# A change to a kernel

A Trainium2 kernel in raw Bass. Each change is traced through the code before it is run; then its result is given, and at the end why.

## The inputs

From the reference program:

~~~python
D_MODEL = 1024
BATCH = 1
SEQ = 512
DEPTH = 1
ROPE_THETA = 10000.0
NORM_EPS = 1e-6
Q_BLOCK = 128
DIFF_HEADS = 4
DIFF_HEAD_DIM = 64
DIFF_V_DIM = 2 * DIFF_HEAD_DIM
DIFF_WIDTH = DIFF_HEADS * DIFF_V_DIM
DIFF_QK_COLS = DIFF_HEADS * 2 * DIFF_HEAD_DIM
MLA_HEADS = 4
MLA_NOPE = 128
MLA_ROPE = 64
MLA_V = 128
MLA_Q_RANK = 384
MLA_KV_RANK = 256
MLA_WIDTH = MLA_HEADS * MLA_V
SPLIT_SIZES = (DIFF_QK_COLS, DIFF_QK_COLS, DIFF_WIDTH, DIFF_WIDTH,
               MLA_Q_RANK, MLA_KV_RANK, MLA_ROPE, MLA_WIDTH,
               D_MODEL, D_MODEL)
IN_COLS = sum(SPLIT_SIZES)
GRID_W = 64
CTX_LEN = 256
N_MIXERS = 2
N_HY_LAYERS = (DEPTH + N_MIXERS - 1) // N_MIXERS
N_ML_LAYERS = DEPTH // N_MIXERS
EPS = 1e-6
SHORT_W = 3
HY_EMB_BANDS = 16
HY_EMB_DIM = 1 + 2 * HY_EMB_BANDS
HY_FILTER_WIDTH = 64
HY_MAX_DECAY = math.log(1e-2) / 0.3
HY_MIN_DECAY = math.log(1e-2) / 1.5
ML_INNER = 2 * D_MODEL
ML_HEADS = 4
ML_HEAD_DIM = ML_INNER // ML_HEADS
ML_QKV_BLOCK = 4
def setup_inputs(seed=0):
    out = dict(first_inputs(seed))
    for name, value in second_inputs(seed + 1).items():
        if name != "x":
            out[name + "_2"] = value
    return out
def setup_inputs(seed=0):
    import zlib
    import numpy as np
    out = dict(_drawn_inputs(seed))
    spreads = {}
    factors = {'diff_lambda_q1': 8.0,
     'diff_lambda_k1': 5.835,
     'diff_lambda_q2': 200.0,
     'diff_lambda_k2': 2.683,
     'diff_subln': 4.235,
     'mla_q_norm': 8.0,
     'mla_kv_norm': 8.0,
     'mod_b_2': 3.383,
     'norm_g_2': 8.0,
     'final_g_2': 19.799,
     'hy_b_in_2': 8.0,
     'hy_sc_b_2': 8.0,
     'hy_f_b1_2': 8.0,
     'hy_f_b2_2': 7.698,
     'hy_f_b3_2': 7.082,
     'hy_freq_2': 8.0,
     'hy_b_out_2': 200.0,
     'ffn_conv_b_2': 59.027}
    for name, (base, spread) in spreads.items():
        noise = np.random.default_rng([zlib.crc32(name.encode()), seed]).standard_normal(out[name].shape)
        drawn = base * np.exp(spread * noise) if base else spread * noise
        out[name] = jnp.asarray(drawn.astype(out[name].dtype))
    for name, factor in factors.items():
        out[name] = (out[name] * factor).astype(out[name].dtype)
    return out
~~~

## The kernel

This version passes the check below. Parts that the changes do not touch are left out, as marked.

~~~python
from contextlib import ExitStack
import math
import numpy as np
import concourse.bass as bass
from concourse import mybir
F32 = mybir.dt.float32
BF16 = mybir.dt.bfloat16
F32R = mybir.dt.float32r
I32 = mybir.dt.int32
ALU = mybir.AluOpType
ACT = mybir.ActivationFunctionType
AX = mybir.AxisListType
P = 128
SEQ, D = 512, 1024
TT = SEQ // P
KD = D // P
NORM_EPS = 1e-6
HEADS = 4
HALF = 32
UNITS = 2 * HEADS
# ... lines 21 to 27 left out
ROWS, COLS = SEQ // 64, 64
# ... lines 29 to 33 left out
NF = SEQ // RES
# ... lines 35 to 39 left out
SLOT = 4096
LINE = 128
# ... lines 42 to 54 stand in the diff
PI_3 = float(np.float32(TWO_PI - PI_1 - PI_2))
ROUNDER = 1.5 * 2.0 ** 23
# ... lines 57 to 59 left out
for _name, _n in (("ident", P), ("norm_in", KD), ("norm_g1", KD), ("norm_g2", KD), ("q_norm", KQ), ("kv_norm", KKV),
                  ("hy_b_in", 24), ("hy_sc_w", 72), ("hy_sc_b", 24), ("conv_w", 9 * KF), ("conv_b", KF),
                  ("mod_b", MOD_TILES), ("minus_t", TT), ("f_b", 3), ("freq", 1), ("subln", 1)):
# ... lines 63 to 67 left out
for _name, _n in (("pos_emb", SEQ), ("f_w1", FW), ("f_w2", FW), ("f_w3", 2 * FW)):
# ... lines 69 to 77 left out
(C_DQ, C_DK, C_DV, C_LAT0, C_LAT1, C_DGATE, C_UQ, C_UKV, C_MGATE, C_GD0, C_GD1, C_GM0, C_GM1,
# ... lines 79 to 85 left out
BY_TOKENS = (C_DQ, C_DK, C_DV, C_LAT0, C_LAT1, C_DGATE, C_MGATE, C_WO0, C_WO1, C_HYO, C_HYO + 1)
LAT_W = (Q_RANK + KV_RANK + 2 * HALF) // 2
PIECE = SLOT // 4
NET_AFTER = (2, 4, 7)
PIECES = 4
# ... lines 91 to 97 stand in the diff
        if name not in sems:
            sems[name] = ctx.enter_context(nc.semaphore(name))
        return sems[name]
    with ctx:
# ... lines 102 to 114 left out
        def part(ap):
            pitch, n = ap.ap[0]
            first, column = divmod(ap.offset, pitch)
            a, b, twin = next(x for x in twins[ap.tensor.name] if x[0] <= column < x[1])
            return bass.AP(twin, first * (b - a) + column - a, [[b - a, n]] + [list(x) for x in ap.ap[1:]])
        x_sb = sb_twice("x_sb", [P, TT, D])
        hT = sb_twice("hT", [P, KD, SEQ])
        ring = sb_twice("ring", [P, RING, SLOT])
        mod_g = sb("mod_g", [P, 2, D])
        row = sb_twice("row", [P, D])
# ... lines 125 to 127 left out
        stat = sb("stat", [P, 96])
# ... lines 129 to 131 left out
        modc = sb("modc", [P, MOD_TILES])
        arena = sb_twice("arena", [P, 111 * 256], [(256 * a, 256 * b) for a, b in ((0, 44), (54, 70), (70, 111))])
        bank = [ctx.enter_context(nc.psum_tensor(f"bank{i}", [P, 512], F32))[:, :] for i in range(8)]
        def at(kb, n, tiles=None):
            ap = arena[:, int(kb * 256):int(kb * 256) + n]
            return ap if tiles is None else ap.rearrange("p (a b) -> p a b", a=tiles)
# ... lines 138 to 152 left out
        cqT = at(91, KQ * SEQ, KQ)
        ckv_low = at(89, 4096, KKV)[:, :, 0:SEQ]
        ckvT = at(71, KKV * SEQ, KKV)
        roped = [at(75, 2048, TT), at(83, 2048, TT)]
        kr2 = at(83, TT * P, TT)
        qr = at(85, 1024, TT)
# ... lines 159 to 165 stand in the diff
        probs1 = [at(54, 1280), at(59, 1280)]
        probs2 = at(64, 1280)
# ... lines 168 to 170 left out
        sgd = at(91, KD * SEQ, KD)
        sgm = at(32, KD * SEQ, KD)
        junk = at(54, D)
        x_norm = at(16, TT * D, TT)
        norm_row = at(48, D)
        fout = at(0, 2 * D)
        wout = [at(8, D), at(24, D)]
        wout_high = [at(12, D), at(28, D)]
        abs_sum = [at(70, 512), at(52, 512)]
        deltas = at(58, D)
        bias_row = at(107, D)[0:1, :]
        norm_half = [at(79, 512)[0:1, :], row[0:1, SEQ:D]]
# ... lines 183 to 187 left out
        h3T = row[:, 0:SEQ]
        rope_tmp = row[:, SEQ:D]
        fwd_tab = at(75, 1024, 8)
        inv_tab = at(79, 1024, 8)
# ... lines 192 to 197 left out
        x0c = at(0, KD * SEQ, KD)
# ... lines 199 to 222 left out
        MHALF, ONE, NLAM, RNORM, SUBLN = 64, 68, 69, 78, 86
        def st(c, n=1, parts=P):
            return stat[0:parts, c:c + n]
        def chunk(c):
            return ring[:, slot_of(c), :]
        def chunk_landed(eng, c, more=0):
            i = sum(slot_of(b) == slot_of(c) for b in range(C_DK, c + 1))
            eng.wait_ge(sem(f"chunk_landed{slot_of(c)}"), 16 * i + more)
# ... lines 231 to 240 left out
        FIRST_GATE = len(pieces)
        pieces += [(C_GD0, j, "fill_done", j + 5) for j in range(4)]
        pieces += [((C_GD1, C_GM0, C_GM1)[j // 4], j % 4, "gate_done", j + 1) for j in range(12)]
        FIRST_PD = len(pieces)
# ... lines 245 to 313 left out
        cq_low = chunk(C_UQ)[:, KQ * UQ_W:KQ * UQ_W + KQ * SEQ].rearrange("p (k t) -> p k t", k=KQ)
# ... lines 315 to 322 left out
        def _(sp):
            for m in range(TT):
                sp.dma_start(x_sb[:, m, :], x_d[m * P:(m + 1) * P, :]).then_inc(sem(f"x_in{m}"), 16)
            def load_chunk(c):
                before = [b for b in range(c) if slot_of(b) == slot_of(c)]
                if before:
                    name, count = chunk_used[before[-1]]
                    sp.wait_ge(sem(name), count)
                n = {C_UQ: KQ * UQ_W, C_UKV: KKV * UKV_W}.get(c, SLOT)
# ... lines 332 to 338 stand in the diff
            for c in range(C_DK, C_HYO + 2):
                if c != C_FOUT:
                    load_chunk(c)
                if c == C_WO0:
                    sp.wait_ge(sem("merge_done"), KD)
                    sp.dma_start(fout, stream_d[C_FOUT][:, 0:2 * D]).then_inc(sem("fout_in"), 16)
            for m in range(TT):
                sp.dma_start(x_sb[:, m, :], spill_d[m * P:(m + 1) * P, :]).then_inc(sem(f"x_in{m}"), 16)
            load_chunk(C_UP)
            load_chunk(C_UP + 1)
            with nc.sync.Fori(0, 7, 2) as past:
                for t in range(2):
                    c = C_UP + 2 + t
                    sp.wait_ge(sem("up_done"), 4 * past + 4 * (t + 1))
                    sp.dma_start(chunk(c), stream_d[past + c]).then_inc(sem(f"chunk_landed{slot_of(c)}"), 16)
            for c in range(C_UP + 10, N_CHUNKS):
                load_chunk(c)
            for m in range(TT):
                sp.wait_ge(sem("y_ready"), m + 1)
                sp.dma_start(out_d[m * P:(m + 1) * P, 512:D], out_tok[m][:, 512:D]).then_inc(sem("y_stored"), 16)
            sp.wait_ge(sem("y_stored"), 32 * TT)
        @block.tensor
        def _(pe):
            held = {}
            def take(b, name, count):
                if b in held and held[b] != (name, count):
                    pe.wait_ge(sem(held[b][0]), held[b][1])
                held[b] = (name, count)
# ... lines 367 to 580 left out
            def fill(u, qs=range(PIECES), last=True):
# ... lines 582 to 600 left out
                else:
                    pe.wait_ge(sem("piece_low"), FIRST_GATE + u - 4 + 1)
# ... lines 603 to 606 left out
            def values(u, between=None):
# ... lines 608 to 614 left out
                def weigh(i):
# ... lines 616 to 619 left out
                    product(bank[7][:, i * P:(i + 1) * P],
                            [(pT[i % 2][:, j * P:(j + 1) * P], v[:, j, h * P:(h + 1) * P])
                             for j in range(i + 1)]).then_inc(sem("pv_done"), 1)
# ... lines 623 to 634 left out
            def turn_output(u):
                pe.wait_ge(sem("o_ready"), u + 1)
# ... lines 637 to 689 left out
            for i in range(2 * KD):
                o = ((qT, kT), (qn, dv))[i // KD]
                d = i % KD
                if d == 0:
                    pe.wait_ge(sem("oT_low"), (HEADS, UNITS)[i // KD])
                if i % 2 == 0:
                    pe.wait_ge(sem("piece_low"), FIRST_PD + i // 2 + 1)
# ... lines 697 to 701 left out
            def abs_norm(n):
# ... lines 703 to 705 left out
                nc.tensor.matmul(bank[b][0:1, :], st(ONE), abs_sum[n], start=True, stop=True).then_inc(sem("norm_done"), 1)
# ... lines 707 to 777 left out
            def taps_spectrum(c):
# ... lines 779 to 784 left out
                take(1, "spec_copied", 2 * i + 1)
                transform(1, [table(2)], even, odd)
                take(0, "spec_read", i + 1)
                transform(0, [table(0)], even, odd)
                take(2, "spec_copied", 2 * i + 2)
                transform(2, [table(1), table(3)], even, odd)
                take(3, "spec_read", i + 1)
                transform(3, [table(1), minus_3], odd, even)
            def z_spectrum(c):
                pe.wait_ge(sem("zT_out"), 2 * c + 2)
                z = lambda res: zT[:, res, c * CH:(c + 1) * CH]
                for b, res in ((1, 2), (0, 0), (3, 3), (2, 1)):
                    take(b, "spec_read", Z_SPEC[c] + 1)
                    transform(b, [table(res)], z, z)
            def turn_normed(tag, src, k, banks):
# ... lines 800 to 804 left out
                take(b, f"{tag}_high", k + 1)
                turn(b, [src[:, m, k * P:(k + 1) * P] for m in range(TT)]).then_inc(sem(f"{tag}_turned"), 1)
            pe.wait_ge(sem("tables_in"), 32)
            taps_spectrum(0)
            def second_spectrum():
                pe.wait_ge(sem("n2_full"), KD)
                taps_spectrum(1)
# ... lines 812 to 826 stand in the diff
            first_tiles(FIRST_HYZ, x_low, 4, "hyz_done", "n2", lambda i: ("hyz_conv", i + 1),
# ... lines 828 to 832 left out
            def turn_z(c):
                pe.wait_ge(sem("z_ready"), c + 1)
                take(7, "zT_out", c + 1)
                z = z_buf[c % 2].rearrange("p (m r) -> p r m", r=RES)
                turn(7, [z[:, res, :] for res in range(RES)]).then_inc(sem("z_turned"), 1)
            def inverse(i):
                c, cs = i // 2, slice(i % 2 * P, (i % 2 + 1) * P)
                if i == 0:
                    pe.wait_ge(sem("tables_in"), 48)
                pe.wait_ge(sem("spec_read"), Z_SPEC[c] + 1)
                b = inverse_bank(i)
                take(b, "y_out", i + 1)
                for res in range(RES):
                    ins = product(bank[b][:, res * NF:(res + 1) * NF],
                                  [(uv_block(c, P_BLOCK[res])[:, cs], inv_tab[:, res, :]),
                                   (uv_block(c, Q_BLOCK[res])[:, cs], inv_tab[:, RES + res, :])])
# ... lines 849 to 855 stand in the diff
            for c in (1, 2):
# ... lines 857 to 914 left out
            first = PIECES + 8
# ... lines 916 to 931 left out
        def _(act):
            def wait(name, count):
                act.wait_ge(sem(name), count)
            def copy(out, in_):
                return nc.scalar.activation(out, in_, ACT.Copy)
            def split_high(p, past=0):
                if p < PIECES:
                    wait(f"first_landed{p}", 16)
                else:
                    chunk_landed(act, pieces[p][0], 4 * past)
                if p >= PIECES:
                    name, count = piece_done(p - PIECES)
                    wait(name, 2 * past + count)
                low, high = piece_parts(p)
                copy(part(high), low).then_inc(sem("piece_high"), 1)
            squares = [0]
            def square(x, c, name, i, scratch=junk):
# ... lines 949 to 951 left out
                assert squares[0] == squares_at(name, i)
                nc.scalar.activation(scratch[:, 0:x.shape[1]], x, ACT.Square, accum_out=st(c)).then_inc(sem("squares_done"), 1)
# ... lines 954 to 957 left out
            split_high(0)
            split_high(1)
            for k in range(KD):
                wait("n1_turned", k + 1)
# ... lines 962 to 969 stand in the diff
            def net_out(i):
# ... lines 971 to 984 left out
            def qk_out(i):
                wait("qk_turned", i + 1)
                if i < 4:
                    ins = nc.scalar.activation(qT[:, i, :], bank[i], ACT.Identity, scale=-DIFF_SCALE)
# ... lines 989 to 1016 stand in the diff
            for m in range(TT):
                square(lat[:, m, 0:Q_RANK], SS_L + m, "lat", 2 * m, cqT[:, 0, :])
# ... lines 1019 to 1028 stand in the diff
            dgate_out(0)
            dgate_out(1)
            for i in range(KQ + KKV):
# ... lines 1032 to 1037 left out
                    ins = nc.scalar.activation(part(cqT[:, i, :]), b, ACT.Identity, scale=sm("q_norm", i))
                else:
# ... lines 1040 to 1053 stand in the diff
                if h == 1:
                    for b in range(2):
# ... lines 1056 to 1062 left out
            def exps(u, maps=(0, 1)):
                latent = u >= HEADS
                base = 32 * (u % 2)
                for a in maps[0:1] if latent else maps:
# ... lines 1067 to 1071 left out
                    for i in range(TT):
# ... lines 1073 to 1075 left out
                        nc.scalar.activation(p, bank[b][:, c:c + n], ACT.Exp, bias=sums[:, base + 4 * a + i:base + 4 * a + i + 1],
                                             scale=-1.0,
                                             accum_out=sums[:, base + 8 + 4 * a + i:base + 9 + 4 * a + i]).then_inc(sem("exp_out"), 1)
            def output_squares(u):
# ... lines 1080 to 1083 left out
                for m in range(TT):
                    ins = nc.scalar.activation(o_sq[:, m, :], o[:, m, :], ACT.Square, accum_out=st(c + m))
# ... lines 1086 to 1089 left out
            def probs_out(u):
                for i in range(TT):
                    n = 4 * u + i
                    wait("p_turned", n + 1)
                    if n >= 2:
                        wait("pv_done", n - 1)
                    copy(pT[i % 2][:, 0:(i + 1) * P], bank[5 + i % 2][:, 0:(i + 1) * P]).then_inc(sem("pT_out"), 1)
            def output_out(u):
# ... lines 1098 to 1104 left out
                nc.scalar.activation(kT[:, u, :], bank[6], ACT.Identity, scale=st(SUBLN))
                nc.scalar.activation(part(qT[:, u, :]), bank[6], ACT.Identity, scale=st(SUBLN)).then_inc(sem("oT_out"), 1)
            for m in range(2):
                split_high(FIRST_MGATE + m)
            mv_out(0)
            exps(0, (0,))
            split_high(FIRST_MGATE + 2)
# ... lines 1112 to 1114 left out
            split_high(FIRST_MGATE + 3)
            mv_out(3)
            fill_out(0)
            for u in range(UNITS):
# ... lines 1119 to 1124 stand in the diff
                        output_squares(u)
                for p in GATE_PIECES[u]:
                    split_high(FIRST_GATE + p)
                if u >= 2:
                    output_out(u - 2)
                if u + 1 < UNITS:
                    fill_out(u + 1)
            act.dma_start(early, early_d).then_inc(sem("early_in"), 16)
            split_high(FIRST_GATE + 6)
            split_high(FIRST_GATE + 7)
            for i in range(12):
                if i - 2 in NET_AFTER:
                    net_out(NET_AFTER.index(i - 2))
                split_high(FIRST_GATE + 8 + i)
                wait("gate_done", i + 1)
                dst = sgd[:, 4 + i, :] if i < 4 else sgm[:, i - 4, :]
                nc.scalar.activation(dst, bank[i % 4], ACT.Sigmoid).then_inc(sem("gate_out"), 1)
                if i in (1, 2):
# ... lines 1143 to 1151 stand in the diff
            wait("gate_done", 12)
# ... lines 1153 to 1167 stand in the diff
            for d in range(KD):
                if d < KD - 1:
                    wait("merge_out", KD + d + 1)
                if d == KD - 1:
                    split_high(FIRST_WO + PIECES - 1)
                    wait("merge_out", KD + d + 1)
                copy(part(hT[:, d, :]), sgd[:, d, :]).then_inc(sem("sgd_high"), 1)
                if d in (1, 3, 5):
                    split_high(FIRST_WO + d // 2)
# ... lines 1177 to 1196 left out
            def square_x2(m):
                wait("x2_ready", m + 1)
                act.dma_start(spill_d[m * P:(m + 1) * P, :], x_sb[:, m, :]).then_inc(sem(f"x_in{m}"), 16)
# ... lines 1200 to 1206 left out
            split_high(FIRST_WO + PIECES)
            abs_out(1)
            decay_out(3)
            for p in range(FIRST_WO + PIECES + 1, FIRST_HYZ):
                split_high(p)
# ... lines 1212 to 1220 left out
            split_high(FIRST_HYZ)
            square_x1(TT - 1)
# ... lines 1223 to 1228 stand in the diff
                wait("spec_done", 4 * n + 1)
# ... lines 1230 to 1237 left out
            def high_out(tag, s, banks, ks=range(KD)):
                for k in ks:
                    wait(f"{tag}_turned", k + 1)
                    nc.scalar.activation(part(hT[:, k, :]), bank[banks[k % len(banks)]], ACT.Identity,
                                         scale=modc[:, (2 * s + 1) * KD + k:(2 * s + 1) * KD + k + 1],
                                         bias=modc[:, 2 * s * KD + k:2 * s * KD + k + 1]).then_inc(sem(f"{tag}_high"), 1)
            spec_first(0)
            split_high(FIRST_HYZ + 2)
            spec_second(0)
            split_high(FIRST_HYZ + 3)
# ... lines 1248 to 1257 left out
            def hyz_out(i):
# ... lines 1259 to 1262 left out
                split_high(FIRST_HYZ + PIECES + i)
            def hyx_out(i):
                wait("hyx_done", i + 1)
                hy_out(x0c[:, i, :], hyx_bank(i), i, "hyx_out")
                split_high(FIRST_HYX + PIECES + i)
# ... lines 1268 to 1282 left out
            hyz_out(3)
# ... lines 1284 to 1295 stand in the diff
                z_out(2 * c)
# ... lines 1297 to 1314 left out
            for p in range(FIRST_HYO + PIECES, FIRST_UP):
                split_high(p)
# ... lines 1317 to 1319 left out
            for p in range(FIRST_UP, FIRST_UP + 2):
                split_high(p)
            for m in range(TT):
                wait("hyo_out", TT + m + 1)
                square(x_sb[:, m, 512:D], SS + m, "x3", m)
            act.dma_start(row[:], rows_d[2:3, :].partition_broadcast(P).rearrange("p a d -> p (a d)")).then_inc(sem("row_in"), 16)
            split_high(FIRST_UP + 2)
            split_high(FIRST_UP + 3)
# ... lines 1328 to 1341 left out
            def silu(j, past=0):
                wait("conv_done", past + j)
                c = conv[(j - 1) % 2]
                nc.scalar.activation(c, c, ACT.Silu).then_inc(sem("silu_out"), 1)
# ... lines 1346 to 1355 left out
            for p in range(FIRST_DOWN + 4, len(pieces)):
                split_high(p)
            def store_left(m):
                wait("x_rs", 2 * TT + m + 1)
                nc.scalar.activation(out_tok[m][:, 0:512], out_tok[m][:, 0:512], ACT.Copy, scale=st(RS_L + m)).then_inc(sem("y_left"), 1)
                wait("y_left", m + 1)
                act.dma_start(out_d[m * P:(m + 1) * P, 0:512], out_tok[m][:, 0:512]).then_inc(sem("y_stored"), 16)
# ... lines 1363 to 1365 left out
            for m in range(TT):
                wait("down_out", TT + m + 1)
                square(x_sb[:, m, 512:D], SS_L + m, "x4", m, x4_squares)
# ... lines 1369 to 1372 left out
        def _(pool):
            steps = [0]
            def wait(name, count):
                pool.wait_ge(sem(name), count)
            def link(ins):
                steps[0] += 1
                ins.then_inc(sem("pool_step"), 1)
                pool.wait_ge(sem("pool_step"), steps[0])
            def rsqrt(dst, src, n, width, name):
                link(nc.gpsimd.tensor_scalar(st(dst, n), st(src, n), 1.0 / width, NORM_EPS, ALU.mult, ALU.add))
                nc.gpsimd.tensor_tensor(st(dst, n), st(dst, n), st(MHALF, n), ALU.pow).then_inc(sem(name), 1)
            def mean_left(left, name):
                wait("squares_done", squares_at(name, TT - 1))
                link(nc.gpsimd.tensor_scalar(st(left, TT), st(left, TT), 1.0 / D, NORM_EPS, ALU.mult, ALU.add))
            def rsqrt_sum(dst, src, left, name):
                link(nc.gpsimd.tensor_scalar(st(dst), st(src), 1.0 / D, st(left), ALU.mult, ALU.add))
                nc.gpsimd.tensor_tensor(st(dst), st(dst), st(MHALF), ALU.pow).then_inc(sem(name), 1)
            link(nc.gpsimd.memset(st(MHALF, 4), -0.5))
            nc.gpsimd.memset(st(ONE), 1.0).then_inc(sem("one_ready"), 1)
# ... lines 1392 to 1399 stand in the diff
                rsqrt(RS_L + 4, SS_L + 4, 4, KV_RANK, "roots")
            def head_roots(h):
                wait("o_ss", h + 1)
                rsqrt(RS_H + 4 * (h % 2), SS_H + 4 * (h % 2), 4, P, "roots")
            def subtract(low, high):
                return nc.gpsimd.tensor_tensor(part(low), low, part(high), ALU.subtract)
# ... lines 1406 to 1427 stand in the diff
            def z_product(c):
# ... lines 1429 to 1439 left out
            def sum_wout(n):
                for d, op in ((0, ALU.add), (1, ALU.subtract)):
                    nc.gpsimd.tensor_tensor(wout[n][:, 512 * d:512 * d + 512], fout[:, 512 * n:512 * n + 512],
                                            fout[:, D + 512 * n:D + 512 * n + 512], op).then_inc(sem("wout_sum"), 1)
# ... lines 1444 to 1456 left out
            def root_x1(m):
                wait("squares_done", squares_at("x1", m))
                rsqrt(RS + m, SS + m, 1, D, "x_rs")
# ... lines 1460 to 1516 left out
        def _(dve):
            steps = [0]
            V = nc.vector
            def wait(name, count):
                dve.wait_ge(sem(name), count)
            def link(ins):
                steps[0] += 1
                ins.then_inc(sem("dve_step"), 1)
                dve.wait_ge(sem("dve_step"), steps[0])
# ... lines 1526 to 1539 left out
            for m in range(TT):
                wait("roots", m + 1)
                V.tensor_scalar(x1_norm[:, m, :], x_sb[:, m, :], st(RS + m), None, ALU.mult).then_inc(sem("n1_scaled"), 1)
# ... lines 1543 to 1635 left out
            V.tensor_scalar(st(SUBLN), sm("subln", 0), 1.0 - LAMBDA_INIT, None, ALU.mult).then_inc(sem("subln_ready"), 1)
# ... lines 1637 to 1653 left out
            def combine(u):
# ... lines 1655 to 1657 left out
                if u >= HEADS:
                    for i in range(TT):
                        V.reciprocal(r1[:, i:i + 1], sums[:, base + 8 + i:base + 9 + i]).then_inc(sem("probs_ready"), 1)
                    return
                weighted = sums[:, base + 16:base + 20]
                V.reciprocal(r1, sums[:, base + 8:base + 12])
                link(V.tensor_scalar(weighted, sums[:, base + 8:base + 12], st(NLAM), None, ALU.mult))
                wait("exp_out", exps_before(u + 1))
                link(V.reciprocal(ratio, sums[:, base + 12:base + 16]))
                link(V.tensor_tensor(ratio, ratio, weighted, ALU.mult))
# ... lines 1668 to 1671 left out
            def output(u):
                base = 32 * (u % 2)
                o = o_tok[u % 2]
                wait("pv_done", 4 * u + 4)
# ... lines 1676 to 1679 left out
            def gate_output(u):
                h, o = u % HEADS, o_tok[u % 2]
                wait("o_read", u + 1)
                if u < HEADS:
                    wait("roots", TT + 2 + u + 1)
                    r = st(RS_H + 4 * (u % 2), 4).unsqueeze(2).broadcast_to([P, TT, P])
                    link(V.tensor_tensor(o, o, r, ALU.mult))
# ... lines 1687 to 1691 left out
                V.tensor_tensor(o, o, g[:, :, h * P:(h + 1) * P], ALU.mult).then_inc(sem("o_ready"), 1)
            def split_output(u):
                high, low = ((qn, dv) if u >= HEADS else (qT, kT))
# ... lines 1695 to 1702 stand in the diff
                    c = modc[:, (2 * s + 1) * KD:(2 * s + 2) * KD]
                    ins = V.scalar_tensor_tensor(out=c, in0=c, scalar=1.0, in1=small[:, SMALL[name]], op0=ALU.add, op1=ALU.mult)
                ins.then_inc(sem("modc_ready"), 1)
            wait("lambda_exps", 1)
            link(V.tensor_scalar(st(NLAM), sums[:, 61:62], sums[:, 60:61], LAMBDA_INIT, ALU.subtract, ALU.subtract))
# ... lines 1708 to 1712 left out
            for u in range(UNITS - 1):
# ... lines 1714 to 1716 left out
                for p in GATE_PIECES[u]:
                    split_low(FIRST_GATE + p)
# ... lines 1719 to 1722 left out
            gate_output(UNITS - 2)
            split_output(UNITS - 4)
# ... lines 1725 to 1733 stand in the diff
                    net_layer(NET_AFTER.index(p - FIRST_GATE - 7))
# ... lines 1735 to 1738 left out
            for d in range(KD):
                wait("merge_done", d + 1)
                V.tensor_tensor(sgd[:, d, :], sgd[:, d, :], bank[d], ALU.mult).then_inc(sem("merge_out"), 1)
                if d % 2:
                    split_low(FIRST_PD + 4 + d // 2)
            for d in range(KD):
                wait("merge_done", KD + d + 1)
                wait("merge_out", KD + d)
                link(V.tensor_tensor(bank[d], sgm[:, d, :], bank[d], ALU.mult))
                V.tensor_tensor(sgd[:, d, :], sgd[:, d, :], bank[d], ALU.add).then_inc(sem("merge_out"), 1)
                if d in (3, 5):
# ... lines 1750 to 1755 stand in the diff
                wait("abs_ready", 2 * i + 2)
                ins = V.tensor_tensor(both if t else a, both, abs_tap(i, 1), ALU.max)
                if t:
                    link(ins)
# ... lines 1760 to 1762 left out
            def bias_tap(n):
                s = slice(n * 512, n * 512 + 512)
                wait("norm_done", n + 1)
                V.tensor_copy(norm_half[n], bank[NORM_BANK[n]][0:1, :]).then_inc(sem("norm_read"), 1)
                wait("norm_read", n + 1)
                link(V.tensor_tensor(bias_row[:, s], bias_row[:, s], norm_half[n], ALU.mult))
# ... lines 1769 to 1772 left out
            link(V.tensor_tensor(hy_mid[:], small[:, SMALL["hy_b_in"]],
# ... lines 1774 to 1799 left out
            def scale_n2(m):
                wait("x2_rs", m + 1)
                wait("x2_ready", m + 1)
                V.tensor_scalar(x_norm[:, m, :], x_sb[:, m, :], st(RS2 + m), None, ALU.mult).then_inc(sem("n2_scaled"), 1)
# ... lines 1804 to 1836 left out
            def input_full(tag, s, banks, x, ks=range(KD)):
                for k in ks:
                    wait(f"{tag}_high", k + 1)
                    V.tensor_scalar(x[:, k, :], bank[banks[k % len(banks)]], modc[:, (2 * s + 1) * KD + k:(2 * s + 1) * KD + k + 1],
                                    modc[:, 2 * s * KD + k:2 * s * KD + k + 1], ALU.mult, ALU.add).then_inc(sem(f"{tag}_full"), 1)
# ... lines 1842 to 1881 left out
            def pointwise(c, beside):
# ... lines 1883 to 1904 left out
                first = step(by_first(ma, x, k_ab[:, 0:2, cs]))
# ... lines 1906 to 1918 left out
                first = step(by_first(ma, u, k_cd[:, 0:2, cs]))
# ... lines 1920 to 1950 left out
            def short_conv(out, b, tile):
# ... lines 1952 to 1954 left out
                return V.scalar_tensor_tensor(out=out[:, 0:SEQ - 1], in0=bank[b][:, 1:SEQ], scalar=w(2), in1=out[:, 0:SEQ - 1],
# ... lines 1956 to 1962 left out
            def inverse_out(i):
# ... lines 1964 to 1967 left out
                V.scalar_tensor_tensor(out=x, in0=y, scalar=st(RNORM + i), in1=x, op0=ALU.mult,
# ... lines 1969 to 1986 left out
            hyz_conv(2)
# ... lines 1988 to 1997 stand in the diff
                hyz_conv(4 * c + 4)
                hyz_conv(4 * c + 5)
# ... lines 2000 to 2005 stand in the diff
                    inverse_out(1)
# ... lines 2007 to 2013 left out
            wait("row_in", 16)
            wait("modg_in", 16)
            link(V.tensor_tensor(row[:], row[:], mod_g[:, 0, :], ALU.mult))
            for m in range(TT):
                wait(f"x_in{m}", 64)
                link(V.tensor_tensor(x_sb[:, m, :], x_sb[:, m, :], row[:], ALU.add))
            for i in range(2 * TT + 1):
                if i < 2 * TT:
# ... lines 2022 to 2025 left out
                    link(V.tensor_tensor(t, bank[(i + 4) % 8], mod_g[:, 0, s], ALU.mult))
                    V.tensor_tensor(x_sb[:, m, s], x_sb[:, m, s], t, ALU.add).then_inc(sem("hyo_out"), 1)
                if i > TT:
# ... lines 2029 to 2031 left out
                    V.tensor_scalar(x_norm[:, m, :], x_sb[:, m, :], st(RS + m), None, ALU.mult).then_inc(sem("n3_scaled"), 1)
# ... lines 2033 to 2064 left out
            for i in range(2 * TT + 1):
                if i < 2 * TT:
# ... lines 2067 to 2073 left out
                    wait("row_in", 32)
                    link(V.tensor_tensor(out_tok[m][:, s], x_sb[:, m, s], row[:, s], ALU.mult))
                if i > TT:
                    m = i - TT - 1
                    wait("x_rs", 2 * TT + m + 1)
                    V.tensor_scalar(out_tok[m][:, 512:D], out_tok[m][:, 512:D], st(RS_L + m), None, ALU.mult).then_inc(sem("y_ready"), 1)
# ... lines 2080 to 2101 left out
def kernel(**inputs):
# ... lines 2103 to 2155 left out
    for name, v, n in (("norm_in", a["norm_in"][0], KD), ("norm_g1", a["norm_g_2"][0, 0], KD),
# ... lines 2157 to 2160 left out
                       ("mod_b", a["mod_b_2"][0, by_use], MOD_TILES)):
# ... lines 2162 to 2182 left out
    arrays = {
        "x_in": a["x"][0], "pos_in": np.ascontiguousarray(a["positions"][0].reshape(TT, P).T.astype(np.int32)),
        "weights_in": stream, "mod_w_in": mod, "cond_in": a["c_2"], "small_in": small, "early_in": early,
        "rowed_in": rowed, "masks_in": masks.reshape(P, 2 * P).astype(ml_dtypes.bfloat16),
        "tables_in": _transform_tables(), "deltas_in": deltas, "rows_in": rows,
    }
    arrays = {k: np.ascontiguousarray(v) for k, v in arrays.items()}
    nc = _bacc.Bacc("TRN2", target_bir_lowering=False, num_devices=1)
    args = [nc.dram_tensor(k, v.shape, mybir.dt.from_np(v.dtype), kind="ExternalInput").ap() for k, v in arrays.items()]
# ... lines 2192 to 2197 stand in the diff
~~~

## The check

Each version is built for the chip and then run in the instruction-level simulator with its race detector on. The run must end, and the outputs must be finite and agree with the reference within bounds. A version can fail by a data race, a semaphore race, a deadlock, NaN or inf, wrong values, a read of memory that it has not written, or a refusal by the build. The simulator fills memory that was never written with NaN and refuses most reads of bytes that still belong to an earlier tile. The race detector takes semaphore waits and drains, with what follows from them, as order. Queue order serves between TensorE's matmuls and transposes, except in the row-tile case below; on another engine it does not order a compute instruction's write after an earlier compute instruction's read, whatever the distance. It also counts as data races, when nothing orders them, two engines on one PSUM bank and 32-partition quadrant, reads included; two matmuls from different row tiles of one tiling mode into one bank and quadrant; and two Pool instructions in which different Q7 cores both read or both write the same 16 partitions, the cores being counted from each operand's start partition. A wait on an engine's compute instruction covers its earlier compute instructions. Most reads of SBUF or PSUM bytes last written under another tensor's name are refused, padding included.

## Change 1, to the kernel above

~~~diff
--- before.py
+++ after.py
@@ -42,13 +42,13 @@
 RING = 3
 MASKED = 1e30
 MOD_TILES = 6 * KD
-MOD_BUFFERS = 4
-LATENT_ROOTS_AFTER = 34
+MOD_DVE = 18
+MOD_POOL = MOD_TILES - MOD_DVE
+DVE_LOAD_AFTER = (2, 3, 5, 7, 8, 10, 12, 13, 15, 17, 19, 20, 22, 24, 25, 27)
+MOD_SUMS_AFTER_GATE = (0, 0, 2, 1, 2, 2, 1, 2, 2, 1, 2, 1)
+MOD_SUMS_AFTER_PIECE = (3, 3, 4, 4)
 GATE_PIECES = ((), (), (0,), (1,), (2,), (3,), (4, 5), ())
 UQ_W, UKV_W = 768, 1024
-MOD_BY_PIECE = {4: (0, 0), 5: (0, 0), 6: (0, 3), 7: (3, 7), 8: (7, 8), 9: (8, 10), 10: (10, 12), 11: (12, 15), 12: (15, 16),
-                13: (16, 18), 14: (18, 18), 15: (21, 23), 16: (23, 23), 17: (23, 25), 18: (25, 26), 19: (26, 26),
-                20: (30, 30), 21: (30, 30), 22: (30, 32), 23: (32, 32)}
 TWO_PI = 2.0 * math.pi
 PI_1 = 6.28125
 PI_2 = float(np.float32(np.round((TWO_PI - PI_1) * 2 ** 20) / 2 ** 20))
@@ -91,7 +91,7 @@
 def slot_of(c):
     return RING - 1 if c == C_FOUT else (c if c < C_FOUT else c - 1) % (RING - 1)
 def build_program(nc, x_d, pos_d, stream_d, mod_d, cond_d, small_d, early_d, rowed_d, masks_d,
-                  tables_d, deltas_d, rows_d, spill_d, mod_row_d, out_d):
+                  tables_d, deltas_d, rows_d, spill_d, norm_row_d, mod_row_d, out_d):
     ctx = ExitStack()
     sems = {}
     def sem(name):
@@ -159,7 +159,8 @@
         dgate = at(75, 2048, TT)
         mgate = at(83, 2048, TT)
         cond_row = mod_g[:, 0, :]
-        modw = [at(99, D), at(103, D), at(65, D), mod_g[:, 1, :]]
+        modw_pool = [mod_g[:, 1, :], at(65, D), at(69, D)]
+        modw_dve = [at(75, D), at(79, D)]
         x1_norm = at(75, TT * D, TT)
         rowed = at(107, N_ROWED)
         cos_t, sin_t, nsin_t = (at(109 + 0.5 * i, 128) for i in range(3))
@@ -332,7 +333,6 @@
                 sp.dma_start(chunk(c)[:, 0:n], stream_d[c][:, 0:n]).then_inc(sem(f"chunk_landed{slot_of(c)}"), 16)
             for p in range(PIECES):
                 sp.dma_start(piece_parts(p)[0], stream_d[C_DQ][:, p * PIECE:(p + 1) * PIECE]).then_inc(sem(f"first_landed{p}"), 16)
-            sp.dma_start(cond_row, cond_d.partition_broadcast(P).rearrange("p a d -> p (a d)")).then_inc(sem("cond_in"), 16)
             sp.dma_start(rowed, rowed_d).then_inc(sem("constants_in"), 16)
             sp.dma_start(pos_sb[:], pos_d).then_inc(sem("constants_in"), 16)
             sp.dma_start(masks[:], masks_d.rearrange("p (a b) -> p a b", a=2)).then_inc(sem("constants_in"), 16)
@@ -812,15 +812,6 @@
                 abs_norm(1)
             def turn_n2(k):
                 turn_normed("n2", x_norm, k, N2_BANKS)
-            def norms_by_channel():
-                pe.wait_ge(sem("norm_read"), 2)
-                take(2, "rnorm_read", 1)
-                for n in range(2):
-                    for c in range(4):
-                        j = 4 * n + c
-                        ins = nc.tensor.matmul(bank[2][:, j:j + 1], norm_half[n][:, c * P:(c + 1) * P],
-                                               stat[0:1, ONE:ONE + 1], start=True, stop=True)
-                    ins.then_inc(sem("rnorm_done"), 1)
             def late_taps(i):
                 if i % 2:
                     taps_spectrum(2 + i // 2)
@@ -849,7 +840,6 @@
                 ins.then_inc(sem("y_done"), 1)
             turn_z(0)
             hyz(4)
-            norms_by_channel()
             turn_z(1)
             hyz(5)
             z_spectrum(0)
@@ -962,8 +952,6 @@
                 nc.scalar.activation(part(hT[:, k, :]), bank[k % 4], ACT.Identity, scale=sm("norm_in", k)).then_inc(sem("n1_high"), 1)
                 if k in (1, 3):
                     split_high(2 + k // 2)
-            wait("cond_in", 16)
-            nc.scalar.activation(cond_row, cond_row, ACT.Silu).then_inc(sem("cond_ready"), 1)
             for i, t in enumerate((sin_t, cos_t)):
                 wait("angle_ready", i + 1)
                 nc.scalar.activation(t, t, ACT.Sin).then_inc(sem("rope_table"), 1)
@@ -989,28 +977,25 @@
                 else:
                     ins = copy(kT[:, i - 4, :], bank[i - 4])
                 ins.then_inc(sem("qk_out"), 1)
-            def mod_sums(first, end):
-                for j in range(first, end):
+            mod_sums_done = [0]
+            def mod_sums(n):
+                for j in range(mod_sums_done[0], mod_sums_done[0] + n):
                     wait("mod_scaled", j + 1)
-                    w = modw[j % MOD_BUFFERS]
+                    w = modw_pool[j % len(modw_pool)]
                     nc.scalar.activation(w, w, ACT.Copy, accum_out=modc[:, j:j + 1]).then_inc(sem("mod_summed"), 1)
+                mod_sums_done[0] += n
             for p in range(4, 15):
                 split_high(p)
-                mod_sums(*MOD_BY_PIECE[p])
             for i in range(8, 12):
                 input_out(i)
-            mod_sums(18, 21)
             for i in range(4):
                 qk_out(i)
             for p in range(15, 20):
                 split_high(p)
-                mod_sums(*MOD_BY_PIECE[p])
             for i in range(12, 16):
                 input_out(i)
-            mod_sums(26, 30)
             for p in range(20, 24):
                 split_high(p)
-                mod_sums(*MOD_BY_PIECE[p])
             for i in range(16, 20):
                 input_out(i)
             wait("in_out", 12)
@@ -1019,10 +1004,8 @@
                 square(lat[:, m, Q_RANK:Q_RANK + KV_RANK], SS_L + 4 + m, "lat", 2 * m + 1, cqT[:, 0, :])
             for i in range(4, 8):
                 qk_out(i)
-            mod_sums(32, 36)
             for k in range(KQ):
                 split_high(FIRST_UQ + k)
-                mod_sums(36 + k, 37 + k)
             def dgate_out(m):
                 wait("dgate_done", tile_done(4, m))
                 nc.scalar.activation(dgate[:, m, :], bank[4 + m], ACT.Silu).then_inc(sem("dgate_out"), 1)
@@ -1040,14 +1023,11 @@
                     ins = nc.scalar.activation(part(ckvT[:, i - KQ, :]), b, ACT.Identity, scale=sm("kv_norm", i - KQ))
                 ins.then_inc(sem("lat_out"), 1)
             dgate_out(3)
-            mod_sums(39, 43)
             split_high(FIRST_UKV)
             for h in range(HEADS):
                 wait("latq_done", TT + h + 1)
                 nc.scalar.activation(qn[:, h, :], bank[4 + h], ACT.Identity, scale=-MLA_SCALE).then_inc(sem("qn_out"), 1)
-                mod_sums(43 + h, 44 + h)
             split_high(FIRST_UKV + 1)
-            mod_sums(47, 48)
             for h in range(HEADS):
                 wait("latk_done", h + 1)
                 copy(kn[:, h, :], bank[4 + h]).then_inc(sem("latk_out"), 1)
@@ -1119,6 +1099,8 @@
                 probs_out(u)
                 if u == HEADS:
                     nc.scalar.activation(mgate, mgate, ACT.Silu).then_inc(sem("mgate_ready"), 1)
+                    wait("cond_in", 16)
+                    nc.scalar.activation(cond_row, cond_row, ACT.Silu).then_inc(sem("cond_ready"), 1)
                 if u + 1 < UNITS:
                     exps(u + 1)
                     if u < HEADS:
@@ -1143,9 +1125,7 @@
                     output_out(UNITS - 3 + i)
                 if i == 2:
                     nc.scalar.activation(sgd[:, 0:4, :], sgd[:, 0:4, :], ACT.Sigmoid).then_inc(sem("sgd_ready"), 1)
-            wait("gates_ready", 1)
-            act.dma_start(mod_row_d.rearrange("a (t p) -> p (a t)", p=P), modc[:, 4 * KD:MOD_TILES],
-                          allow_slow_non_contiguous=True).then_inc(sem("mod_row_out"), 16)
+                mod_sums(MOD_SUMS_AFTER_GATE[i])
             act.dma_start(norm_row, rows_d[0:1, :].partition_broadcast(P).rearrange("p a d -> p (a d)")).then_inc(sem("norm_row_in"), 16)
             wait("o_ready", UNITS)
             act.dma_start(bias_row, rows_d[3:4, :]).then_inc(sem("filter_rows_in"), 16)
@@ -1153,15 +1133,16 @@
             for m in range(TT):
                 act.dma_start(x_sb[:, m, :], x_d[m * P:(m + 1) * P, :]).then_inc(sem(f"x_in{m}"), 16)
             split_high(FIRST_PD + 4)
+            mod_sums(MOD_SUMS_AFTER_PIECE[0])
             act.dma_start(minus[:], tables_d[:, 2048:2304]).then_inc(sem("tables_in"), 16)
-            act.dma_start(at(75, 1024), tables_d[:, 0:1024]).then_inc(sem("tables_in"), 16)
-            wait("mod_row_out", 16)
-            act.dma_start(mod_g[:].rearrange("p a b -> p (a b)"),
-                          mod_row_d.partition_broadcast(P).rearrange("p a d -> p (a d)")).then_inc(sem("modg_in"), 16)
             wait("h3_ready", 1)
             act.dma_start(deltas, deltas_d.partition_broadcast(P).rearrange("p a d -> p (a d)")).then_inc(sem("filter_rows_in"), 16)
             for p in range(FIRST_PD + 5, FIRST_PD + 8):
                 split_high(p)
+                mod_sums(MOD_SUMS_AFTER_PIECE[p - FIRST_PD - 4])
+            assert mod_sums_done[0] == MOD_POOL
+            wait("mod_dve_done", MOD_DVE)
+            act.dma_start(at(75, 1024), tables_d[:, 0:1024]).then_inc(sem("tables_in"), 16)
             def wout_split(n):
                 wait("wout_sum", 2 * n + 2)
                 copy(part(wout_high[n]), wout[n]).then_inc(sem("wout_high"), 1)
@@ -1223,6 +1204,9 @@
             square_x2(TT - 2)
             split_high(FIRST_HYZ + 1)
             square_x2(TT - 1)
+            wait("gates_ready", 1)
+            act.dma_start(mod_row_d.rearrange("a (t p) -> p (a t)", p=P), modc[:, 4 * KD:MOD_TILES],
+                          allow_slow_non_contiguous=True).then_inc(sem("mod_row_out"), 16)
             def spec_first(n):
                 if n:
                     wait("spec_read", n)
@@ -1284,12 +1268,20 @@
             spec_copy(K_SPEC[3])
             z_out(0)
             hyz_out(4)
-            wait("rnorm_done", 2)
-            act.dma_start(inv_tab, tables_d[:, 1024:2048].rearrange("p (a b) -> p a b", a=8)).then_inc(sem("tables_in"), 16)
-            act.dma_start(row[:], rows_d[1:2, :].partition_broadcast(P).rearrange("p a d -> p (a d)")).then_inc(sem("row_in"), 16)
+            wait("norm_read", 2)
+            for n in range(2):
+                act.dma_start(norm_row_d[:, n * 512:n * 512 + 512], norm_half[n]).then_inc(sem("norm_row_out"), 16)
             z_out(1)
             hyz_out(5)
             spec_copy(Z_SPEC[0])
+            wait("norm_row_out", 32)
+            act.dma_start(st(RNORM, KD), norm_row_d.rearrange("a (k p) -> p (a k)", p=P),
+                          allow_slow_non_contiguous=True).then_inc(sem("norm_cols_in"), 16)
+            wait("mod_row_out", 16)
+            act.dma_start(mod_g[:].rearrange("p a b -> p (a b)"),
+                          mod_row_d.partition_broadcast(P).rearrange("p a d -> p (a d)")).then_inc(sem("modg_in"), 16)
+            act.dma_start(inv_tab, tables_d[:, 1024:2048].rearrange("p (a b) -> p a b", a=8)).then_inc(sem("tables_in"), 16)
+            act.dma_start(row[:], rows_d[1:2, :].partition_broadcast(P).rearrange("p a d -> p (a d)")).then_inc(sem("row_in"), 16)
             for c in (1, 2):
                 hyz_out(4 * c + 2)
                 hyz_out(4 * c + 3)
@@ -1392,8 +1384,15 @@
             for m in range(TT):
                 wait("squares_done", squares_at("n1", m))
                 rsqrt(RS + m, SS + m, 1, D, "roots")
-            def load_mod(j):
-                pool.dma_start(modw[j % MOD_BUFFERS], mod_d[:, j * D:(j + 1) * D]).then_inc(sem(f"modw_in{j % MOD_BUFFERS}"), 16)
+            def load_pool(j):
+                b = j % len(modw_pool)
+                pool.dma_start(modw_pool[b], mod_d[:, j * D:(j + 1) * D]).then_inc(sem(f"modw_in{b}"), 16)
+            def load_dve(j):
+                if j >= len(modw_dve):
+                    wait("mod_dve_done", j - len(modw_dve) + 1)
+                a = (MOD_POOL + j) * D
+                b = j % len(modw_dve)
+                pool.dma_start(modw_dve[b], mod_d[:, a:a + D]).then_inc(sem(f"modw_dve_in{b}"), 16)
             def latent_roots():
                 wait("squares_done", squares_at("lat", 7))
                 rsqrt(RS_L, SS_L, 4, Q_RANK, "roots")
@@ -1406,22 +1405,27 @@
             def split_low(p, past=0):
                 wait("piece_high", past + (p + 1))
                 subtract(*piece_parts(p)).then_inc(sem("piece_low"), 1)
-            chunk_landed(pool, C_DK)
-            for j in range(MOD_BUFFERS - 1):
-                load_mod(j)
+            latent_roots()
+            pool.dma_start(cond_row, cond_d.partition_broadcast(P).rearrange("p a d -> p (a d)")).then_inc(sem("cond_in"), 16)
+            for h in range(HEADS):
+                head_roots(h)
             wait("cond_ready", 1)
-            for j in range(MOD_TILES):
-                w = modw[j % MOD_BUFFERS]
-                wait(f"modw_in{j % MOD_BUFFERS}", 16 * (j // MOD_BUFFERS + 1))
-                nc.gpsimd.tensor_tensor(w, w, cond_row, ALU.mult).then_inc(sem("mod_scaled"), 1)
-                if j + MOD_BUFFERS - 1 < MOD_TILES:
+            load_pool(0)
+            wait("o_ready", HEADS)
+            load_dve(0)
+            load_dve(1)
+            wait("pv_done", 4 * UNITS)
+            load_pool(1)
+            for j in range(MOD_POOL):
+                b = j % len(modw_pool)
+                wait(f"modw_in{b}", 16 * (j // len(modw_pool) + 1))
+                nc.gpsimd.tensor_tensor(modw_pool[b], modw_pool[b], cond_row, ALU.mult).then_inc(sem("mod_scaled"), 1)
+                if j + 2 < MOD_POOL:
                     if j:
                         wait("mod_summed", j)
-                    load_mod(j + MOD_BUFFERS - 1)
-                if j == LATENT_ROOTS_AFTER:
-                    latent_roots()
-            for h in range(HEADS):
-                head_roots(h)
+                    load_pool(j + 2)
+                if j in DVE_LOAD_AFTER:
+                    load_dve(len(modw_dve) + DVE_LOAD_AFTER.index(j))
             def hid_low_out(j):
                 wait("hid_high", j + 1)
                 subtract(hid[:, j, :], hid_high(j)).then_inc(sem("hid_low"), 1)
@@ -1695,8 +1699,15 @@
                 high, low = high[:, u % HEADS, :], low[:, u % HEADS, :]
                 wait("oT_out", u + 1)
                 V.tensor_tensor(part(low), low, part(high), ALU.subtract).then_inc(sem("oT_low"), 1)
+            def mod_tile(j):
+                b = j % len(modw_dve)
+                wait(f"modw_dve_in{b}", 16 * (j // len(modw_dve) + 1))
+                c = MOD_POOL + j
+                V.scalar_tensor_tensor(out=modw_dve[b], in0=modw_dve[b], scalar=1.0, in1=cond_row, op0=ALU.mult, op1=ALU.mult,
+                                       accum_out=modc[:, c:c + 1]).then_inc(sem("mod_dve_done"), 1)
             def modulation():
-                wait("mod_summed", MOD_TILES)
+                wait("mod_summed", MOD_POOL)
+                wait("mod_dve_done", MOD_DVE)
                 V.tensor_tensor(modc[:], modc[:], small[:, SMALL["mod_b"]], ALU.add).then_inc(sem("gates_ready"), 1)
                 wait("gates_ready", 1)
                 for s, name in enumerate(("norm_g1", "norm_g2")):
@@ -1725,9 +1736,10 @@
             output(UNITS - 1)
             gate_output(UNITS - 1)
             split_output(UNITS - 3)
-            modulation()
+            wait("cond_ready", 1)
             for p in range(FIRST_GATE + 6, FIRST_PD + 4):
                 split_low(p)
+                mod_tile(p - FIRST_GATE - 6)
                 if p in (FIRST_GATE + 8, FIRST_GATE + 9):
                     split_output(p - FIRST_GATE + UNITS - 10)
                 if p - FIRST_GATE - 7 in NET_AFTER:
@@ -1750,6 +1762,7 @@
                     split_low(FIRST_WO + (d - 3) // 2)
             split_low(FIRST_WO + 2)
             split_low(FIRST_WO + 3)
+            modulation()
             def add_abs(i):
                 n, t = i // 4, i % 4
                 a, both = abs_sum[n], abs_tap(i, 0)
@@ -1988,10 +2001,6 @@
             hyz_conv(3)
             taps_groups(3)
             hyz_conv(4)
-            wait("rnorm_done", 2)
-            V.reciprocal(st(RNORM, KD), bank[2][:, 0:KD]).then_inc(sem("rnorm_read"), 1)
-            wait("rnorm_read", 1)
-            link(V.tensor_scalar(st(RNORM, KD), st(RNORM, KD), 2.0 / (2 * SEQ), None, ALU.mult))
             hyz_conv(5)
             pointwise(0, lambda j: hyz_conv(6 + j))
             for c in (1, 2):
@@ -2000,6 +2009,9 @@
                 pointwise(c, lambda j: hyz_conv(4 * c + 6 + j))
             hyx_conv(0)
             hyx_conv(1)
+            wait("norm_cols_in", 16)
+            link(V.reciprocal(st(RNORM, KD), st(RNORM, KD)))
+            link(V.tensor_scalar(st(RNORM, KD), st(RNORM, KD), 2.0 / (2 * SEQ), None, ALU.mult))
             inverse_out(0)
             def last_beside(j):
                 if j:
@@ -2192,6 +2204,7 @@
     out = nc.dram_tensor("y_out", (SEQ, D), F32, kind="ExternalOutput").ap()
     spill = nc.dram_tensor("x_spill", (SEQ, D), F32, kind="Internal").ap()
     mod_row = nc.dram_tensor("mod_row", (1, 2 * D), F32, kind="Internal").ap()
-    build_program(nc, *args, spill, mod_row, out)
+    norm_row = nc.dram_tensor("norm_row", (1, D), F32, kind="Internal").ap()
+    build_program(nc, *args, spill, norm_row, mod_row, out)
     r = _run(nc, [arrays], core_ids=[0])
     return r.results[0]["y_out"].reshape(1, SEQ, D)
~~~

### Trace

1. The hunks, in order.
- Constants: 48 modulation tiles become MOD_DVE = 18 and MOD_POOL = 30; three schedule tuples are added.
- `build_program` gains `norm_row_d`, a DRAM row of 1024.
- `modw` becomes `modw_pool` (mod_g[:,1], at 65, at 69) and `modw_dve` (at 75, at 79).
- SP loses the `cond_row` load; PE loses `norms_by_channel` (bank 2, `rnorm_done`, `take(2, "rnorm_read", 1)`).
- ACT: the `cond_row` Silu moves to u == 4; the sums move to the gate loop and pieces; the `mod_row` store, `modg_in` load, tables load, `inv_tab` and `row` loads move; a DRAM round trip for the norms is added.
- Pool: latent and head roots come first, then the loads and products.
- DVE: `mod_tile` is added, `modulation()` moves after the merge, and the reciprocal moves.

2. Counts of the schedules. MOD_SUMS_AFTER_GATE: 0+0+2+1+2+2+1+2+2+1+2+1 = 16. MOD_SUMS_AFTER_PIECE: 3+3+4+4 = 14. The total is 30, as `assert mod_sums_done[0] == MOD_POOL` wants. DVE_LOAD_AFTER has 16 entries plus two initial loads: 18. The DVE loop spans FIRST_GATE+6 to FIRST_PD+3; FIRST_PD = FIRST_GATE + 4 + 12 = FIRST_GATE + 16 if FIRST_GATE pieces include 4 + 12, but GATE_PIECES numbers 0 to 5, pieces 6, 7 and 8+i for i to 11 reach FIRST_GATE+19.

3. Resolving that disagreement. `FIRST_GATE = len(pieces)` precedes 4 + 12 = 16 pieces, so FIRST_GATE+16 is FIRST_PD, and ACT's gate loop splits FIRST_GATE+8+i up to FIRST_GATE+19 = FIRST_PD+3; then FIRST_PD+4 to +7. The DVE range is therefore 6 to 19, which is 14 trips, p-FIRST_GATE-6 = 0 to 13. Does tile 14 to 17 run? The printed DVE loops afterwards show `split_low(FIRST_PD + 4 + d // 2)` under `if d % 2:`, unchanged, with no `mod_tile`. The diff adds exactly one call, `mod_tile(p - FIRST_GATE - 6)`, inside `for p in range(FIRST_GATE + 6, FIRST_PD + 4)`.

4. Could FIRST_PD be further off? `pieces += [(C_GD0, j, ...) for j in range(4)]`, then `range(12)`, then `FIRST_PD = len(pieces)`; nothing lies between them. So the range has 16 + 4 - 6 = 14 members. `mod_dve_done` would reach 14 from this loop. ACT's `wait("mod_dve_done", MOD_DVE)` needs 18, and so does `modulation()`. Every line that the diff adds or changes is visible, `mod_tile` is a new function, and left-out lines are unchanged between hunks, so no hidden line can call it. The hunk context around the loop, "net_layer(...)", shows no second call either.

5. Is the NET_AFTER test consistent with that range? `p - FIRST_GATE - 7 in NET_AFTER`, with values 2, 4, 7, gives p = FIRST_GATE + 9, 11, 14, within 6 to 19. ACT's matching `if i - 2 in NET_AFTER` gives i = 4, 6, 9. `split_output(p - FIRST_GATE + UNITS - 10)` at 8 and 9 gives 6 and 7, the last two units. All agree with a loop of 14 trips. PE's `pe.wait_ge(sem("piece_low"), FIRST_PD + i // 2 + 1)` has i to 15, hence FIRST_PD+8 pieces: 20 to 24 from FIRST_GATE, matching DVE's four further splits at d = 1, 3, 5, 7. The count of 14 stands.

6. Following Pool's DVE loads with 14 tiles. `load_dve(j)` waits for `mod_dve_done` >= j-1 when j >= 2. Load 15 needs 14, which can be met; load 16 needs 15. That load comes at `DVE_LOAD_AFTER.index(j) == 14`, so at Pool's j = 25. With `mod_dve_done` stuck at 14, Pool halts after scaling tile 25, `mod_scaled` = 26.

7. Following ACT. After the gate loop 16 sums are done; piece +4 adds 3 (19), +5 adds 3 (22), +6 adds 4 (26), +7 wants 4 more. `mod_sums` then waits for `mod_scaled` >= 27, which Pool never reaches. DVE meanwhile runs the merge and then `modulation()`: `wait("mod_summed", MOD_POOL)` needs 30. ACT needs Pool, Pool needs DVE tile 14, and no such instruction exists. The WO splits on ACT after the merge wait behind this as well.

8. The remaining buffers, briefly. Does `modw_pool` at 65 and 69 race with `probs2` = at 64, 1280 elements (kb 64 to 69), and whatever follows? `wait("pv_done", 4 * UNITS)` precedes `load_pool(1)` and the later ones, by when the probabilities are consumed through pT. at(69, D) spans kb 69 to 73, so it crosses the `arena` range boundary 70 and `ckvT` from 71; the split twin matters only for `part`. `load_pool(0)` into mod_g[:,1] follows `cond_ready`, a fresh place.

9. `modw_dve` at 75 and 79 lies on `dgate` (75 to 83), read by `gate_output` for u < 4; `wait("o_ready", HEADS)` stands before `load_dve(0)`, and the fourth increment closes all four heads. `cond_row` loading is followed by `cond_in` and `cond_ready`, which Pool and DVE both wait on. VectorE reading two SBUF inputs from partition 0 is legal by quadrant, as the Trainium skill's VectorE page asks.

10. The norm round trip. `norm_half[n]` is stored after `norm_read` >= 2, read back after `norm_row_out` 32, and DVE waits `norm_cols_in` 16 before the reciprocal. The `row[:]` load into `norm_half[1]`'s bytes comes after that wait on ACT's queue. On the Trainium skill's DMA page the full completion count means that the data has landed, so this order holds. The deleted `take(2, ...)` has its partner increment deleted too, and `rnorm_done` has no printed waiter left.

11. Is the build likely to refuse before the run? The one new assertion counts 30 and holds; `DVE_LOAD_AFTER.index` is in range; `MOD_SUMS_AFTER_PIECE` indices are p-FIRST_PD-4 = 1 to 3. `accum_out` on `scalar_tensor_tensor` with op1 mult is a new form on DVE, fp32 throughout; the Trainium skill does not say that it is refused.

12. One check on step 3: ACT's split in the gate loop runs FIRST_GATE+8 to FIRST_GATE+19, and `for p in range(FIRST_PD + 5, FIRST_PD + 8)` continues from FIRST_GATE+21, with +20 split just before. All consistent with 16 gate pieces.

13. Weighing: the DVE loop issues 14 of 18 modulation tiles, on every schedule. Pool's seventeenth DVE load waits for a fifteenth completion that nobody issues, and DVE and ACT stand behind it. No printed race is met earlier with comparable certainty. The forecast is a hang.

Verdict before the run: it deadlocks (chance of passing: 4 in 100).

### Result

The version deadlocked.

~~~text
DeadlockException: Deadlock detected!
simulate(): machine quiescent with 7 timeline(s) still parked — deadlock:
  Core 0: ACT waits for DVE, DVE waits for PL, PL waits for ACT.
  The program has branches, so an instruction said to be still to come may never run.
  Core 0: ACT is stuck at I-5564 (DMACopy, kernel.py:1139): h3_ready (Sem170) is 0 and must be >= 1. DVE I-7487 (TensorTensor, kernel.py:1748) would add 1, but comes 1 instruction after I-7485, where DVE is stuck.
  Core 0: DVE is stuck at I-7485 (TensorScalarPtr, kernel.py:1706): modw_dve_in1 (Sem249) is 96 and must be >= 112. PL I-6479 (DMACopy, kernel.py:1395) would add 16, but comes 1 instruction after I-6477, where PL is stuck; 2 more instructions would add to it.
  Core 0: PL is stuck at I-6477 (DMACopy, kernel.py:1389): mod_summed (Sem217) is 19 and must be >= 20. ACT I-5569 (Activation, kernel.py:985) would add 1, but comes 3 instructions after I-5564, where ACT is stuck; 10 more instructions would add to it.
  Core 0: PE is stuck at I-2211 (EventSemaphore, just before kernel.py:375): piece_low (Sem133) is 53 and must be >= 54. PL I-6546 (TensorTensor, kernel.py:1404) would add 1, but comes 36 instructions after I-6477, where PL is stuck; 85 more instructions would add to it.
  Core 0: SP is stuck at I-102 (DMACopy, kernel.py:333): merge_done (Sem117) is 8 and must be >= 16. PE I-2223 (Matmult, kernel.py:375) would add 1, but comes 12 instructions after I-2211, where PE is stuck; 7 more instructions would add to it.
~~~

## Trying a fix

DVE waits in `mod_tile(13)` for `modw_dve_in1` >= 112, Pool's `load_dve(13)`. `DVE_LOAD_AFTER` places that load after Pool's tile 20, where Pool first needs `mod_summed` >= 20. ACT's added sums give 16 in the gate loop and 3 in `MOD_SUMS_AFTER_PIECE[0]`, so 19; ACT then waits for `h3_ready`, one instruction behind DVE's tile 13. The cycle closes. A twentieth sum must precede that wait: moving one from the last entry keeps the total at 14 and leaves the `deltas` load guarded. The same schedule has a second slip: DVE's loop runs pieces FIRST_GATE+6 to +19, tiles 0 to 13, while `MOD_DVE` is 18. The four DVE splits at d = 1, 3, 5, 7 of the merge are the places for tiles 14 to 17.

~~~diff
--- before.py
+++ after.py
@@ -47,5 +47,5 @@
 DVE_LOAD_AFTER = (2, 3, 5, 7, 8, 10, 12, 13, 15, 17, 19, 20, 22, 24, 25, 27)
 MOD_SUMS_AFTER_GATE = (0, 0, 2, 1, 2, 2, 1, 2, 2, 1, 2, 1)
-MOD_SUMS_AFTER_PIECE = (3, 3, 4, 4)
+MOD_SUMS_AFTER_PIECE = (4, 3, 4, 3)
 GATE_PIECES = ((), (), (0,), (1,), (2,), (3,), (4, 5), ())
 UQ_W, UKV_W = 768, 1024
@@ -1754,4 +1754,5 @@
                 if d % 2:
                     split_low(FIRST_PD + 4 + d // 2)
+                    mod_tile(FIRST_PD - FIRST_GATE - 2 + d // 2)
             for d in range(KD):
                 wait("merge_done", KD + d + 1)
~~~

Sums now stand at 20, 23, 27 and 30. Loads 14 to 17 need 22, 24, 25 and 27 sums and 13 to 16 finished DVE tiles, all reachable with the new calls, whose indices are 14 to 17. `mod_dve_done` then reaches 18. The remaining risk lies in what the hang hid: the norm round trip, the later `modulation()`, and left-out users of the buffers or of `modc`. Chance of passing: 77 in 100.

The patched version passed the check.

The run confirms both hunks together: no ring remains and all 18 DVE tiles are issued. Neither hunk was run alone, and the version was not run on a chip. The patch cures the fault and keeps the split of 30 and 18 tiles. ACT does one more sum before the `minus` and `deltas` loads. A larger last entry in `MOD_SUMS_AFTER_GATE`, with one less after the pieces, is another place, untested. The try's "A twentieth sum must precede that wait" is too strict: issuing load 13 earlier, with the entries 19 and 20 of `DVE_LOAD_AFTER` moved to 18 and 19, would also open that ring, untested.

## Why change 1 failed

The deciding rule follows from the code: engines run their waits in order, so a ring of waits never clears. The old code also had the `h3_ready` wait, but finished all 48 sums far earlier. The second fault's rule is that a wait for a total needs increments that add up to that total when the code runs. A chip would hang too: the Trainium skill's page on hangs names unsatisfiable semaphore waits.

The trace in hindsight. The forecast of a hang was right. The reported ring is not the one traced; steps 3 and 4, finding 14 `mod_tile` calls against 18, found a second real fault, which the patched version repairs as well.

Step 4, "`mod_dve_done` would reach 14", and step 6, "stuck at 14": in the run it reaches 13. Step 6, "halts after scaling tile 25, `mod_scaled` = 26": Pool halts after tile 20, at 21. Step 7, "+5 adds 3 (22)": the `h3_ready` wait stands first, so sums stop at 19. "DVE meanwhile runs the merge and then `modulation()`" is false, as DVE is in tile 13; so is "Pool needs DVE tile 14", as Pool waits for ACT's twentieth sum. Step 13's "Pool's seventeenth DVE load waits" is not reached; the fourteenth is missing. Its "issues 14 of 18 modulation tiles, on every schedule" counts the calls in the code; the run issues 13.

Step 9's "which Pool and DVE both wait on" holds for `cond_ready` alone; ACT is the engine that waits for `cond_in`.

Step 5's "20 to 24 from FIRST_GATE" is one too many: the four further splits are FIRST_PD + 4 to FIRST_PD + 7, which is 20 to 23.

The `h3_ready` wait was printed, its increment left out.

To carry over. When a stream of tiles is shared among engines, count each consumer's calls against its total, and at every foreign wait placed between the calls check that its producer does not need, directly or through other engines, the calls still behind that wait.
